# A change to a kernel

A Trainium2 kernel in Tile. Each change is traced through the code before it is run; then its result is given, and at the end why.

## The inputs

From the reference program:

~~~python
D_MODEL = 1024
BATCH = 1
SEQ = 512
DEPTH = 2
DEC_BATCH = 1
DEC_SEQ = 256
PAST_LEN = 128
GRID_W = 64
HEAD_DIM = 64
NA_HEADS = 8
NA_WIDTH = NA_HEADS * HEAD_DIM
NA_WIN_H_MAX = 8
NA_WIN_W = 16
GQA_Q_HEADS = 8
GQA_KV_HEADS = 2
GQA_Q_WIDTH = GQA_Q_HEADS * HEAD_DIM
GQA_KV_WIDTH = GQA_KV_HEADS * HEAD_DIM
ROPE_AXIS_DIM = HEAD_DIM // 2
ROPE_THETA = 10000.0
Q_BLOCK = 128
EPS = 1e-6
IN_SPLITS = (NA_WIDTH, NA_WIDTH, NA_WIDTH, NA_WIDTH,
             GQA_Q_WIDTH, GQA_KV_WIDTH, GQA_KV_WIDTH, GQA_Q_WIDTH,
             D_MODEL, D_MODEL)
D_IN = sum(IN_SPLITS)
kernel_name = "hybrid_natten_gqa_axial_encoder"
_drawn_inputs = setup_inputs
def setup_inputs(seed: int = 0) -> dict:
    key = jax.random.key(seed)
    ks = jax.random.split(key, 16)
    f32 = jnp.float32
    d = D_MODEL
    nrm = lambda k, shape: jax.random.normal(k, shape, dtype=f32)
    return {
        "x_prompt": nrm(ks[0], (BATCH, SEQ, d)),
        "x_sample": nrm(ks[1], (DEC_BATCH, DEC_SEQ, d)),
        "c_prompt": nrm(ks[2], (BATCH, d)),
        "c_sample": nrm(ks[3], (DEC_BATCH, d)),
        "norm_g": 1.0 + 0.02 * nrm(ks[4], (DEPTH, d)),
        "w_ada": nrm(ks[5], (DEPTH, d, 3 * d)) * (0.5 * d ** -0.5),
        "b_ada": 0.01 * nrm(ks[6], (DEPTH, 3 * d)),
        "w_in": nrm(ks[7], (DEPTH, d, D_IN)) * d ** -0.5,
        "b_gate": 0.01 * nrm(ks[8], (DEPTH, 2 * d)),
        "rpb": 0.02 * nrm(ks[9], (DEPTH, NA_HEADS, 2 * NA_WIN_H_MAX - 1, 2 * NA_WIN_W - 1)),
        "q_norm_g": 1.0 + 0.02 * nrm(ks[10], (DEPTH, HEAD_DIM)),
        "k_norm_g": 1.0 + 0.02 * nrm(ks[11], (DEPTH, HEAD_DIM)),
        "w_pa": nrm(ks[12], (DEPTH, NA_WIDTH, d)) * NA_WIDTH ** -0.5,
        "w_pb": nrm(ks[13], (DEPTH, GQA_Q_WIDTH, d)) * GQA_Q_WIDTH ** -0.5,
        "w_out": nrm(ks[14], (DEPTH, d, d)) * d ** -0.5,
        "final_g": 1.0 + 0.02 * nrm(ks[15], (d,)),
    }
def setup_inputs(seed=0):
    import zlib
    import numpy as np
    out = dict(_drawn_inputs(seed))
    spreads = {}
    factors = {'norm_g': 8.0,
     'b_ada': 8.0,
     'b_gate': 8.0,
     'rpb': 8.0,
     'q_norm_g': 8.0,
     'k_norm_g': 8.0,
     'final_g': 2.847}
    for name, (base, spread) in spreads.items():
        noise = np.random.default_rng([zlib.crc32(name.encode()), seed]).standard_normal(out[name].shape)
        drawn = base * np.exp(spread * noise) if base else spread * noise
        out[name] = __import__('jax').numpy.asarray(drawn.astype(out[name].dtype))
    for name, factor in factors.items():
        out[name] = (out[name] * factor).astype(out[name].dtype)
    return out
~~~

## The kernel

This version passes the check below. Parts that the changes do not touch are left out, as marked.

~~~python
from contextlib import ExitStack
import concourse.bass as bass
import concourse.tile as tile
from concourse import mybir
from concourse._compat import with_exitstack
F32 = mybir.dt.float32
F32R = mybir.dt.float32r
BF16 = mybir.dt.bfloat16
I32 = mybir.dt.int32
AF = mybir.ActivationFunctionType
ALU = mybir.AluOpType
AX = mybir.AxisListType
D = 1024
KC = 8
NP = 512
NS = 256
NT = NP + NS
DEPTH = 2
EPS = 1e-6
# ... lines 20 to 26 stand in the diff
    hidp = ctx.enter_context(tc.tile_pool(name="hidp", bufs=1))
    wp = ctx.enter_context(tc.tile_pool(name="wp", bufs=2))
    vp = ctx.enter_context(tc.tile_pool(name="vp", bufs=2))
    genp = ctx.enter_context(tc.tile_pool(name="genp", bufs=1))
    ppool = ctx.enter_context(tc.tile_pool(name="ppool", bufs=4))
    ptp = ctx.enter_context(tc.tile_pool(name="ptp", bufs=2))
    up = ctx.enter_context(tc.tile_pool(name="up", bufs=1))
    bmp = ctx.enter_context(tc.tile_pool(name="bmp", bufs=2))
    smp = ctx.enter_context(tc.tile_pool(name="smp", bufs=6))
    drp = ctx.enter_context(tc.tile_pool(name="drp", bufs=1, space=bass.MemoryType.DRAM))
    ps_acc = ctx.enter_context(tc.tile_pool(name="ps_acc", bufs=3, space=bass.MemoryType.PSUM))
    ps_s = ctx.enter_context(tc.tile_pool(name="ps_s", bufs=2, space=bass.MemoryType.PSUM))
    ps_t = ctx.enter_context(tc.tile_pool(name="ps_t", bufs=2, space=bass.MemoryType.PSUM))
    ps_o = ctx.enter_context(tc.tile_pool(name="ps_o", bufs=1, space=bass.MemoryType.PSUM))
    ident = const.tile([128, 128], F32, name="ident")
    ones = const.tile([128, 128], F32, name="ones")
    masks = const.tile([128, 4, 256], BF16, name="masks")
    vecs = const.tile([128, 120], F32, name="vecs")
    cst = const.tile([128, 160], F32R, name="cst")
    csil = const.tile([128, 3, 16], F32, name="csil")
    ada_sc = const.tile([128, 8, 2], F32, name="ada_sc")
    ada_t = {}
    for l in range(DEPTH):
        for k in ("a", "shift", "gate"):
            ada_t[l, k] = const.tile([128, 8, 2], F32, name=f"ada_{k}{l}")
    bgh = const.tile([128, 32], F32, name="bgh")
    def v_c():
        return vecs[:, 0:16]
    def v_ng(l):
        return vecs[:, 16 + 8 * l:24 + 8 * l]
    def v_bada(l, s):
        o = 32 + 24 * l + 8 * s
        return vecs[:, o:o + 8]
    v_fg = vecs[:, 112:120]
    def pitch(ap):
        return ap.ap[0]
    def mm(out, lhsT, rhs, start, stop):
        T.matmul(out=out, lhsT=lhsT, rhs=rhs, start=start, stop=stop, skip_group_check=True)
    free = [f"g{i}" for i in range(NGEN)]
    owner = {}
    def galloc(shape, dtype, name):
        tag = free.pop(0)
        t = genp.tile(shape, dtype, tag=tag, name=name)
        owner[id(t)] = (tag, t)
        return t
    def gfree(t):
        tag, _ = owner.pop(id(t))
        free.append(tag)
    step_no = [0]
    later = {}
# ... lines 77 to 82 stand in the diff
        for fn in later.pop(step_no[0], []):
            fn()
    def slot_one():
        for fn in slots.pop(0):
            fn()
    def step(fn):
        fn()
        step_no[0] += 1
        run_later()
        if slots:
            credit[0] += rate[0]
            while credit[0] >= 1.0 and slots:
                credit[0] -= 1.0
# ... lines 96 to 101 stand in the diff
            run_later()
    raws = {}
    wts = {}
    n_half = wst.shape[0]
    loaded = [0]
    def w_load(upto):
        while loaded[0] < min(upto, n_half):
            i = loaded[0]
            r = wp.tile([128, 1024], F32, tag="raw", name="raw")
            S.dma_start(out=r, in_=wst[i])
            raws[i] = r
            loaded[0] += 1
    chunk_of = {}
    pos = [0]
    splits = []
    def plan_chunk(name, nh):
        chunk_of[name] = (pos[0], nh)
        for k in range(nh):
            splits.append((name, k))
        pos[0] += nh
    done_split = [0]
    def split_one():
# ... lines 124 to 127 left out
        w_load(i + 1)
        if k == 0:
            wts[name] = (
# ... lines 131 to 133 left out
        hi, lo = wts[name]
        r = raws.pop(i)
        rv = r.rearrange("p (k n) -> p k n", k=4)
        h = hi[:, 4 * k:4 * k + 4, :]
        A.activation(out=h, in_=rv, func=AF.Copy)
        V.tensor_sub(out=lo[:, 4 * k:4 * k + 4, :], in0=rv, in1=h.bitcast(F32))
        done_split[0] += 1
        w_load(i + 3)
    def need_split(name):
        a, n = chunk_of[name]
        while done_split[0] < a + n:
            split_one()
    def ahead(name, at):
        a, n = chunk_of[name]
        nxt = a + n
        if done_split[0] <= nxt + 1 and done_split[0] >= nxt and nxt < len(splits):
            nm = splits[nxt][0]
            nn = chunk_of[nm][1]
            if done_split[0] < nxt + nn:
                split_one()
    hid = {}
    def make_hid(l, xs):
        rb = rms_bc(xs)
        pend = []
        for k in range(KC):
            x = xs[k]
            hi = hidp.tile([128, NT], F32R, tag=f"hh{k}", name=f"hh{k}")
            lo = hidp.tile([128, NT], F32R, tag=f"hl{k}", name=f"hl{k}")
            t1 = galloc([128, NT], F32, "t1")
            for g, (o, n) in enumerate(((0, NP), (NP, NS))):
                V.scalar_tensor_tensor(
                    out=t1[:, o:o + n], in0=x[:, o:o + n], scalar=ada_t[l, "a"][:, k, g:g + 1],
                    in1=rb[g], op0=ALU.mult, op1=ALU.mult)
                A.activation(out=hi[:, o:o + n], in_=t1[:, o:o + n], func=AF.Identity,
                             bias=ada_t[l, "shift"][:, k, g:g + 1])
            pend.append((k, t1, hi, lo))
            if len(pend) > 1:
                hid_lo(l, *pend.pop(0))
            hid[k] = (hi, lo)
        hid_lo(l, *pend.pop(0))
    def hid_lo(l, k, t1, hi, lo):
        for g, (o, n) in enumerate(((0, NP), (NP, NS))):
            V.scalar_tensor_tensor(
                out=lo[:, o:o + n], in0=t1[:, o:o + n], scalar=ada_t[l, "shift"][:, k, g:g + 1],
                in1=hi[:, o:o + n].bitcast(F32), op0=ALU.add, op1=ALU.subtract)
        gfree(t1)
    sq_state = {}
    def sumsq_add(k, x):
        if k == 0:
            a = galloc([128, NT], F32, "ssq")
            sq_state["a"] = a
            A.activation(out=a, in_=x, func=AF.Square)
        else:
            q = galloc([128, NT], F32, "sq")
            A.activation(out=q, in_=x, func=AF.Square)
            V.tensor_add(out=sq_state["a"], in0=sq_state["a"], in1=q)
            gfree(q)
    def newton(x, n):
        y = smp.tile([128, n], F32, tag=f"ny{n}", name="ny", bufs=1)
        a = smp.tile([128, n], F32, tag=f"na{n}", name="na", bufs=1)
        V.tensor_scalar(out=y.bitcast(I32), in0=x.bitcast(I32), scalar1=1, scalar2=None,
# ... lines 195 to 256 stand in the diff
        def mms(out, i, k, st):
            hh, hl = hid[k]
            sl = slice(128 * i, 128 * i + 128)
            mm(out, hh[:, sl], hi[:, k, :], st, False)
            mm(out, hh[:, sl], lo[:, k, :], False, False)
            mm(out, hl[:, sl], hi[:, k, :], False, k == KC - 1)
        if kouter:
            accs = [ps_acc.tile([128, 2, 256], F32, tag="acc", name="acct") for _ in range(3)]
            for k in range(KC):
                def f(k=k):
                    for i in range(6):
                        mms(accs[i // 2][:, i % 2, :], i, k, k == 0 and i % 2 == 0)
                    if k in (2, 4):
                        ahead(name, k)
                step(f)
# ... lines 272 to 275 left out
        for b in range(3):
            for j in range(4):
                def f(b=b, j=j):
                    if j == 0:
                        cur[b] = ps_acc.tile([128, 2, 256], F32, tag="acc", name="acct")
# ... lines 281 to 288 left out
    def feat_chunk(name, src, nk, evac, ksteps=2):
        need_split(name)
        hi, lo = wts.pop(name)
        cur = {}
        per = ksteps
        def mms(out, m, g, k, st):
            xh, xl = src[k]
            sl = slice(0, NP) if g == 0 else slice(NP, NT)
            ms = slice(128 * m, 128 * m + 128)
            mm(out, hi[:, k, ms], xh[:, sl], st, False)
            mm(out, hi[:, k, ms], xl[:, sl], False, False)
            mm(out, lo[:, k, ms], xh[:, sl], False, k == nk - 1)
        cnt = [0]
        for g in range(2):
            for m in range(2):
                kk = per * (1 + g)
                for k0 in range(0, nk, kk):
                    def f(g=g, m=m, k0=k0, kk=kk):
                        if k0 == 0:
                            if g == 0:
                                cur[m, 0] = ps_acc.tile([128, NP], F32, tag="acc", name="accp")
                            elif m == 0:
                                s_ = ps_acc.tile([128, 2, NS], F32, tag="acc", name="accs")
                                cur[0, 1] = s_[:, 0, :]
                                cur[1, 1] = s_[:, 1, :]
                        for k in range(k0, k0 + kk):
                            mms(cur[m, g], m, g, k, k == 0 and (g == 0 or m == 0))
                        if k0 + kk == nk:
                            if g == 0:
                                evac(m, 0, cur[m, 0])
                            elif m == 1:
# ... lines 320 to 326 left out
    def evac_v(v4, b, acc):
        tiles = slice(2 * b, 2 * b + 2)
# ... lines 329 to 334 left out
        src = acc.rearrange("p t (r e d) -> p (t r) e d", e=2, d=64)
        A.activation(out=hi_o, in_=src, func=AF.Copy)
        V.tensor_sub(out=lo_o, in0=src, in1=hi_o.bitcast(F32))
    def evac_q(Q, hp, src, sl, fold=False, scale=0.125):
# ... lines 339 to 346 left out
        for s, a, b in pieces:
            h, lo = Q[p0:p0 + 64, a:b], Q[p1:p1 + 64, a:b]
            if fold and a == 0:
                h = h.rearrange("p (s n) -> p s n", s=2)
                lo = lo.rearrange("p (s n) -> p s n", s=2)
# ... lines 352 to 357 left out
        A.activation(out=h, in_=src[p0:p0 + 64], func=AF.Copy)
        A.activation(out=Kh[p1:p1 + 64, sl], in_=src[p0:p0 + 64], func=AF.Copy)
        V.tensor_sub(out=Kl[p0:p0 + 64, sl], in0=src[p0:p0 + 64], in1=h.bitcast(F32))
        V.tensor_sub(out=Kl[p1:p1 + 64, sl], in0=src[p0:p0 + 64], in1=h.bitcast(F32))
# ... lines 362 to 365 left out
        A.activation(out=tmp[p0:p0 + 64, 0:n], in_=op[p1:p1 + 64, 0:n], func=AF.Copy, scale=0.5)
        V.scalar_tensor_tensor(out=dst[p0:p0 + 64, o:o + n], in0=op[p0:p0 + 64, 0:n], scalar=0.5,
                               in1=tmp[p0:p0 + 64, 0:n], op0=ALU.mult, op1=ALU.add)
    def evac_pt(t):
        h = ptp.tile([128, 2, 256], F32R, tag="pth", name="pth")
        lo = ptp.tile([128, 2, 256], F32R, tag="ptl", name="ptl")
        A.activation(out=h, in_=t, func=AF.Copy)
        V.tensor_sub(out=lo, in0=t, in1=h.bitcast(F32))
        return h, lo
    def bm_build(l, h):
        U = up.tile([128, 1184], F32, tag="u", name="u")
        base = rpb[l, h]
        S.dma_start(out=U[:, 0:473], in_=bass.AP(base.tensor, base.offset + 236, [[15, 16], [1, 8], [1, 473]]))
        S.dma_start(out=U[:, 474:474 + 709], in_=bass.AP(base.tensor, base.offset, [[15, 32], [1, 4], [1, 709]]))
# ... lines 380 to 385 left out
        def add(o, mk, u, r):
# ... lines 387 to 396 left out
    def na_slots(l, h, base, Q, Kh, Kl, v4, dst, on_done, first):
        st = {}
# ... lines 399 to 439 left out
        def trans(w):
# ... lines 441 to 445 left out
            else:
                for q in range(2):
                    blk = 2 * w + q
                    if blk in (0, 3):
                        src = p_of(0, 0 if blk == 0 else 1)
# ... lines 451 to 499 left out
    def gqa_slots(base, h, Q, Kh, Kl, vg, dst, on_done):
        st = {}
# ... lines 502 to 523 left out
        def exps(i):
            sp, ss = st["s", i]
            P = ppool.tile([128, 512], F32, tag="p", name="gp")
            if i < 4:
                A.activation(out=P, in_=sp, func=AF.Exp, bias=ss[:, 0:1], accum_out=ss[:, 2:3])
            else:
                for j in range(2):
                    A.activation(out=P[:, 256 * j:256 * j + 256], in_=sp[:, 256 * j:256 * j + 256], func=AF.Exp,
                                 bias=ss[:, j:j + 1], accum_out=ss[:, 2 + j:3 + j])
            st["p", i] = P
        def norm(i):
            _, ss = st.pop(("s", i))
# ... lines 536 to 539 left out
            for j in range(n):
                V.tensor_scalar(out=P[:, w * j:w * j + w], in0=P[:, w * j:w * j + w],
                                scalar1=ss[:, 4 + j:5 + j], scalar2=None, op0=ALU.mult)
        def trans(half, w):
            t = ps_t.tile([128, 2, 256], F32, tag="t", name="gtp")
            for q in range(2):
                for j in range(2):
                    if half < 2:
                        b = 2 * w + q
                        src = st["p", 2 * half + j][:, 128 * b:128 * b + 128]
                    else:
                        src = st["p", 4][:, 256 * j + 128 * q:256 * j + 128 * q + 128]
                    T.transpose(t[:, q, 128 * j:128 * j + 128], src, ident)
            st["t", half, w] = t
        def ev(half, w):
            st["pt", half, w] = evac_pt(st.pop(("t", half, w)))
        def pv(half):
            o = ps_o.tile([128, NP], F32, tag="o", name="go")
            nb = 4 if half < 2 else 2
            n = 0
            for b in range(nb):
                for pt in st["pt", half, b // 2]:
                    mm(o[:, 0:256], vg[:, (b if half < 2 else 4 + b), vi, :], pt[:, b % 2, :], n == 0, n == 2 * nb - 1)
                    n += 1
            st["o", half] = o
        def ov(half):
            evac_o(dst, hp, st.pop(("o", half)), 256 * half, 256)
        for i, k in enumerate((0, 1, 2, 3, 8)):
# ... lines 568 to 579 left out
        at(10, lambda: ev(1, 1))
        at(11, lambda: pv(1))
        at(12, lambda: ov(1))
        at(12, lambda: trans(2, 0))
        at(13, lambda: ev(2, 0))
        at(14, lambda: pv(2))
        at(15, lambda: ov(2))
        at(9, on_done)
    bms = {}
    slots_abs = []
    def push_slots(upto=None):
        n = len(slots_abs) if upto is None else min(upto, len(slots_abs))
        while pushed[0] < n:
            slots.append(slots_abs[pushed[0]])
            pushed[0] += 1
# ... lines 595 to 602 stand in the diff
        order += [("za", l, 0), ("za", l, 1)]
# ... lines 604 to 621 stand in the diff
    todo = list(order)
    def nxt(name):
        assert todo.pop(0) == name, name
    with tc.manual_schedule():
        A.dma_start(out=vecs, in_=vec)
        A.dma_start(out=ident, in_=eye)
        V.memset(ones, 1.0)
# ... lines 629 to 637 stand in the diff
        V.scalar_tensor_tensor(out=u, in0=th, scalar=1.0, in1=v_c(), op0=ALU.add, op1=ALU.mult)
        V.tensor_scalar(out=cs, in0=u, scalar1=0.5, scalar2=None, op0=ALU.mult)
        c4 = cst[:, 0:32].rearrange("p (k f) -> p k f", f=4)
        csv = cs.rearrange("p (k g) -> p k g", g=2)
# ... lines 642 to 661 stand in the diff
                cell = {}
                def evv(b, acc):
                    if not cell:
                        cell[0] = vp.tile([128, 6, 4, 128], F32R, tag="v", name="v4")
                    evac_v(cell[0], b, acc)
                token_chunk(("va", l, i), evv, kouter)
                v4s[i] = cell[0]
            va(0, True)
            va(1, False)
            oa = {}
            slots_abs.clear()
            pushed[0] = 0
            slot_base = 0
            for p in range(4):
                nxt(("pair", l, p))
                Qs = [galloc([128, NT], F32R, "Q") for _ in range(2)]
                Khs = [galloc([128, NT], F32R, "Kh") for _ in range(2)]
                Kls = [galloc([128, NT], F32R, "Kl") for _ in range(2)]
# ... lines 680 to 686 left out
                feat_chunk(("pair", l, p), hid, KC, evp)
                oa[p] = galloc([128, NT], F32, "oa")
                for hp in range(2):
                    h = 2 * p + hp
                    def dn(hp=hp, Qs=Qs, Khs=Khs, Kls=Kls):
                        gfree(Qs[hp])
                        gfree(Khs[hp])
                        gfree(Kls[hp])
# ... lines 695 to 697 left out
            gn = galloc([128, 4, 64], F32, "gn")
            S.dma_start(out=gn, in_=gain[l].unsqueeze(0).to_broadcast([128, 4, 64]))
            tr = galloc([128, 6, 2, 64], F32, "tr")
            S.dma_start(out=tr, in_=trig)
            tabs = []
            for w in range(2):
                tb = galloc([128, 6, 2, 64], F32, "tab")
                for s in range(2):
                    V.tensor_mul(out=tb[:, :, s, :], in0=tr[:, :, s, :],
                                 in1=gn[:, 2 * w + s].unsqueeze(1).to_broadcast([128, 6, 64]))
                tabs.append(tb)
            gfree(gn)
            gfree(tr)
            GQ = [None] * 8
            GK = []
            def rope_evac(nh, tab, cell, b, acc):
                w = 64 * nh
                src = acc[:, :, 0:w].rearrange("p t (h d) -> p t h d", d=64)
                if not cell:
                    cell["r"] = [galloc([128, 3, 256], F32, "rr") for _ in range(2 if nh == 4 else 1)]
                    cell["ss"] = smp.tile([128, 6, nh], F32, tag=f"qss{nh}", name="qss", bufs=2)
                r, ss = cell["r"], cell["ss"]
                t1 = galloc([128, 2, nh, 64], F32, "rt1")
                t2 = galloc([128, 2, nh, 64], F32, "rt2")
                sq = galloc([128, 2, nh, 64], F32, "rsq")
                A.activation(out=sq, in_=src, func=AF.Square)
                for j in range(2):
                    i = 2 * b + j
                    cb = tab[:, i, 0, :].unsqueeze(1).to_broadcast([128, nh, 64])
                    V.tensor_mul(out=t1[:, j], in0=src[:, j], in1=cb)
                    for e in range(2):
                        sb = tab[:, i, 1, 32 * e:32 * e + 32].unsqueeze(1).to_broadcast([128, nh, 32])
# ... lines 730 to 732 left out
                    dst = r[i // 3][:, i % 3, :] if nh == 4 else r[0][:, i // 2, w * (i % 2):w * (i % 2) + w]
# ... lines 734 to 739 left out
            def rope_finish(nh, cell):
# ... lines 741 to 745 left out
                for i in range(6):
                    w = 64 * nh
                    dst = r[i // 3][:, i % 3, :] if nh == 4 else r[0][:, i // 2, w * (i % 2):w * (i % 2) + w]
# ... lines 749 to 752 left out
            def qb(i):
                nxt(("qb", l, i))
                cell = {}
# ... lines 756 to 778 left out
            cell = {}
            vg = vp.tile([128, 6, 4, 128], F32R, tag="v", name="vg")
            GK = []
            def kv_evac(b, acc):
# ... lines 783 to 785 left out
                src = acc[:, :, 128:256].rearrange("p t (k d) -> p t k d", d=64)
                for e in range(2):
                    hi = bass.AP(base.tensor, base.offset + 192 * e, [pp, [512, 2], [256, 2], [1, 64]])
                    lo = bass.AP(base.tensor, base.offset + 64 + 64 * e, [pp, [512, 2], [256, 2], [1, 64]])
# ... lines 790 to 794 left out
            def ktr():
# ... lines 796 to 803 left out
                for t_ in cell["r"]:
                    gfree(t_)
                for t_ in tabs:
                    gfree(t_)
# ... lines 808 to 811 left out
            def zev(m, o, zt, chunk, ps, g):
                c, n = RNG[g]
                sl = slice(c, c + n)
                k = 2 * chunk + m
                src = o[k]
                if g == 0:
                    zt[m] = galloc([128, NT], F32, "zt")
                z = zt[m]
                A.activation(out=z[:, sl], in_=ps, func=AF.Tanh, scale=0.5)
                V.scalar_tensor_tensor(out=z[:, sl], in0=z[:, sl], scalar=1.0, in1=ps, op0=ALU.add, op1=ALU.mult)
                if g == 1:
                    def fin():
                        hi = galloc([128, NT], F32R, "zh")
                        lo = galloc([128, NT], F32R, "zl")
                        G.tensor_mul(out=z, in0=z, in1=src)
                        gfree(src)
                        o.pop(k)
                        A.activation(out=hi, in_=z, func=AF.Copy)
                        V.tensor_sub(out=lo, in0=z, in1=hi.bitcast(F32))
                        gfree(z)
                        oaz[k] = (hi, lo)
                    defer(1 + 2 * m, fin)
            def zchunk(kind, o, need):
                for i in range(2):
                    nxt((kind, l, i))
                    zt = {}
                    feat_chunk((kind, l, i), hid, KC, lambda m, g, ps: zev(m, o, zt, i, ps, g))
                flush_later()
            while slots and len(slots_abs) - pushed[0] + len(slots) > 0 and slots:
# ... lines 841 to 845 left out
            for h in range(8):
                if h % 2 == 0:
                    pr = h // 2
                    def alloc_ob(pr=pr):
                        ob[pr] = galloc([128, NT], F32, "ob")
                    while len(slots_abs) <= 12 * h:
                        slots_abs.append([])
                    slots_abs[12 * h].insert(0, alloc_ob)
                def gdn(h=h):
                    gfree(GQ[h])
                    if h % 4 == 3:
                        gfree(GK[h // 4][0])
                        gfree(GK[h // 4][1])
                class Lazy:
                    def __init__(self, pr):
                        self.pr = pr
                    def __getitem__(self, ix):
                        return ob[self.pr][ix]
                gqa_slots(12 * h, h, GQ[h], GK[h // 4][0], GK[h // 4][1], vg, Lazy(h // 2), gdn)
            push_slots()
            mrg = {}
            merged = {}
            rate[0] = len(slots) / 60.0
            for br, (gk, pk) in enumerate((("ga", "pa"), ("gb", "pb"))):
                if br == 1:
                    while slots:
                        slot_one()
# ... lines 873 to 882 stand in the diff
                    def gev(m, g, ps):
                        c, n = RNG[g]
                        bc = 16 * l + 8 * br + 2 * i + m
                        if g == 0:
                            ths[m] = galloc([128, NT], F32, "th")
# ... lines 888 to 896 stand in the diff
                        k = 2 * i + m
                        t = ths[m]
                        V.scalar_tensor_tensor(out=t[:, c:c + n], in0=t[:, c:c + n], scalar=1.0, in1=ps,
                                               op0=ALU.add, op1=ALU.mult)
                        if g == 1:
                            if br == 0:
                                mrg[k] = t
                            else:
                                def fin():
                                    a = mrg.pop(k)
                                    G.tensor_add(out=t, in0=t, in1=a)
                                    gfree(a)
                                    if k >= 6:
                                        hi = hidp.tile([128, NT], F32R, tag=f"hh{k}", name="mh")
                                        lo = hidp.tile([128, NT], F32R, tag=f"hl{k}", name="ml")
                                    else:
                                        hi = galloc([128, NT], F32R, "mh")
                                        lo = galloc([128, NT], F32R, "ml")
                                    A.activation(out=hi, in_=t, func=AF.Copy)
                                    V.tensor_sub(out=lo, in0=t, in1=hi.bitcast(F32))
                                    gfree(t)
                                    merged[k] = (hi, lo)
                                defer(1 + m, fin)
                    feat_chunk((pk, l, i), oaz, 4, yev)
                if br == 1:
                    flush_later()
                for hi, lo in oaz.values():
                    gfree(hi)
                    gfree(lo)
            xn_tiles = [vp.tile([128, 4, NT], F32, tag="v", name="xn") for _ in range(2)]
            xn = [xn_tiles[k // 4][:, k % 4, :] for k in range(KC)]
            xdn = drp.tile([D, NT], F32, name=f"xd{l}")
            xsrc = xT if l == 0 else xd
            res = {}
            def ld(k):
                if k < KC:
                    res[k] = galloc([128, NT], F32, "res")
                    S.dma_start(out=res[k], in_=xsrc[128 * k:128 * k + 128, :])
            ld(0)
            ld(1)
            for i in range(4):
                nxt(("wo", l, i))
                def wev(m, g, ps):
                    c, n = RNG[g]
                    k = 2 * i + m
                    V.scalar_tensor_tensor(out=xn[k][:, c:c + n], in0=ps, scalar=ada_t[l, "gate"][:, k, g:g + 1],
                                           in1=res[k][:, c:c + n], op0=ALU.mult, op1=ALU.add)
                    if g == 1:
                        gfree(res.pop(k))
                        sumsq_add(k, xn[k])
                        if l + 1 < DEPTH:
# ... lines 948 to 960 stand in the diff
        for k in range(KC):
            y = galloc([128, NT], F32, "y")
            for g, (c, n) in enumerate(RNG):
                V.scalar_tensor_tensor(out=y[:, c:c + n], in0=xs[k][:, c:c + n], scalar=v_fg[:, k:k + 1],
                                       in1=rb[g], op0=ALU.mult, op1=ALU.mult)
            S.dma_start(out=yT[128 * k:128 * k + 128, :], in_=y)
            gfree(y)
def _layout(inputs):
    import ml_dtypes
    import numpy as np
    f = np.float32
    g = {k: np.asarray(v) for k, v in inputs.items()}
    def to_T(x, rows):
        cols = x.shape[0] // rows
        return x.reshape(rows, cols, D).transpose(1, 0, 2).reshape(rows * cols, D).T
    xT = np.concatenate([to_T(g["x_prompt"][0], 8), to_T(g["x_sample"][0], 4)], axis=1)
    w_in, w_ada = g["w_in"], g["w_ada"]
    offs = np.cumsum([0, 512, 512, 512, 512, 512, 128, 128, 512, 1024, 1024])
    qa, ka, va, za, qb, kb, vb, zb, ga, gb = [slice(offs[i], offs[i + 1]) for i in range(10)]
    perm = np.concatenate([np.arange(0, 16), np.arange(32, 48), np.arange(16, 32), np.arange(48, 64)])
    def halves(w):
        k = w.shape[0] // 512
        return [w[512 * i:512 * i + 512].reshape(4, 128, 256).transpose(1, 0, 2).reshape(128, 1024) for i in range(k)]
    def hperm(w):
        n = w.shape[1] // 64
        return w.reshape(w.shape[0], n, 64)[:, :, perm].reshape(w.shape[0], n * 64)
# ... lines 987 to 1000 stand in the diff
            st += halves(np.concatenate([cols(w, qa, p, 128), cols(w, ka, p, 128)], axis=1))
        for i in range(2):
            st += halves(hperm(cols(w, qb, i)))
        st += halves(np.concatenate([hperm(w[:, kb]), w[:, vb]], axis=1))
        for i in range(2):
            st += halves(cols(w, za, i))
        for i in range(4):
            st += halves(cols(w, ga, i))
# ... lines 1009 to 1030 stand in the diff
    cT = c.reshape(2, 8, 128).transpose(2, 1, 0).reshape(128, 16)
    vec = np.concatenate(
        [cT] + [col(g["norm_g"][l]) for l in range(DEPTH)] + [col(g["b_ada"][l]) for l in range(DEPTH)]
        + [col(g["b_gate"][l]) for l in range(DEPTH)] + [col(g["final_g"])], axis=1)
    par = np.concatenate([perm[32:], perm[:32]])
    gain = np.stack([np.stack([g["q_norm_g"][l][perm], g["q_norm_g"][l][par],
                               g["k_norm_g"][l][perm], g["k_norm_g"][l][par]]) for l in range(DEPTH)])
    inv = f(10000.0) ** (-np.arange(0, 32, 2, dtype=f) / f(32))
    p = np.arange(512)
    s = np.arange(256)
    row = np.concatenate([p % 8, s % 4]).astype(f)
    colv = np.concatenate([p // 8, s // 4]).astype(f)
    ang = np.concatenate([row[:, None] * inv, colv[:, None] * inv], axis=1).astype(f)
    cs, sn = np.cos(ang).astype(f), np.sin(ang).astype(f)
    trig = np.stack([np.concatenate([cs, cs], axis=1), np.concatenate([-sn, sn], axis=1)], axis=1)
    trig = trig.reshape(6, 128, 2, 64).transpose(1, 0, 2, 3)
    NEG = -1e30
    mask = np.full((128, 4, 256), NEG, dtype=f)
    q = np.arange(128)
    key = np.arange(256)
    qc, kc = q // 8, key // 8
    o = kc[None, :] - qc[:, None] - 8
    mask[:, 0][(o >= -8) & (o <= 7)] = 0
    mask[:64, 1, 0:128] = 0
    mask[64:, 1, 128:256] = 0
    for t in range(2):
        cc = 32 * t + q // 4
        c0 = np.clip(cc - 8, 0, 48)
        kk = key // 4
        ok = (kk[None, :] >= c0[:, None]) & (kk[None, :] < c0[:, None] + 16)
        mask[:, 2 + t][ok] = 0
    mask = mask.astype(ml_dtypes.bfloat16)
    r = g["rpb"]
# ... lines 1064 to 1072 stand in the diff
    from concourse.bass_utils import run_bass_kernel_spmd
    arrays = _layout(inputs)
    nc = bacc.Bacc("TRN2", target_bir_lowering=False, num_devices=1, dynamic_dma_scratch_size=1024)
    args = [
        nc.dram_tensor(f"in_{n}", arrays[n].shape, mybir.dt.from_np(arrays[n].dtype), kind="ExternalInput").ap()
        for n in _INS
    ]
    args.append(nc.dram_tensor("out_y", (D, NT), F32, kind="ExternalOutput").ap())
    with tile.TileContext(nc) as tc:
        trunk(tc, *args)
    r = run_bass_kernel_spmd(nc, [{f"in_{n}": arrays[n] for n in _INS}], core_ids=[0])
    y = r.results[0]["out_y"]
    def back(t, rows):
        cols = t.shape[1] // rows
        return np.ascontiguousarray(t.T.reshape(cols, rows, D).transpose(1, 0, 2).reshape(1, rows * cols, D))
    return back(y[:, :NP], 8), back(y[:, NP:], 4)
~~~

## The check

Each version is built for the chip and then run in the instruction-level simulator with its race detector on. The run must end, and the outputs must be finite and agree with the reference within bounds. A version can fail by a data race, a semaphore race, a deadlock, NaN or inf, wrong values, a read of memory that it has not written, or a refusal by the build. The simulator fills memory that was never written with NaN and refuses most reads of bytes that still belong to an earlier tile. Tile gives a tile its slot at its first write; tiles of one tag take their slots in the order in which the code first writes them, while other ready work may be reordered; a deadlock over slots is found when the kernel is built.

## Change 1, to the kernel above

~~~diff
--- before.py
+++ after.py
@@ -20,7 +20,7 @@
 NGEN = 24
 RPB_LEN = 1184
 @with_exitstack
-def trunk(ctx: ExitStack, tc: tile.TileContext, xT, wst, vec, gain, trig, mask, eye, rpb, yT):
+def trunk(ctx: ExitStack, tc: tile.TileContext, xT, wst, wad, vec, gain, trig, mask, eye, rpb, yT):
     nc = tc.nc
     A, V, G, T, S = nc.scalar, nc.vector, nc.gpsimd, nc.tensor, nc.sync
     const = ctx.enter_context(tc.tile_pool(name="const", bufs=1))
@@ -77,6 +77,9 @@
     slots = []
     credit = [0.0]
     rate = [1.0]
+    side = []
+    scredit = [0.0]
+    srate = [0.5]
     def defer(k, fn):
         later.setdefault(step_no[0] + k, []).append(fn)
     def run_later():
@@ -96,6 +99,16 @@
                 slot_one()
         else:
             credit[0] = 0.0
+        if side:
+            scredit[0] += srate[0]
+            while scredit[0] >= 1.0 and side:
+                scredit[0] -= 1.0
+                side_one()
+        else:
+            scredit[0] = 0.0
+    def side_one():
+        for fn in side.pop(0):
+            fn()
     def flush_later():
         while later:
             step_no[0] += 1
@@ -195,62 +208,126 @@
                         op0=ALU.logical_shift_right)
         V.tensor_scalar(out=y.bitcast(I32), in0=y.bitcast(I32), scalar1=-1, scalar2=0x5F3759DF,
                         op0=ALU.mult, op1=ALU.add)
-        for _ in range(4):
-            V.tensor_mul(out=a, in0=y, in1=y)
+        for _ in range(3):
+            V.scalar_tensor_tensor(out=a, in0=y, scalar=-0.5, in1=y, op0=ALU.mult, op1=ALU.mult)
             V.tensor_mul(out=a, in0=a, in1=x)
-            V.tensor_scalar(out=a, in0=a, scalar1=-0.5, scalar2=1.5, op0=ALU.mult, op1=ALU.add)
-            V.tensor_mul(out=y, in0=y, in1=a)
+            V.scalar_tensor_tensor(out=y, in0=a, scalar=1.5, in1=y, op0=ALU.add, op1=ALU.mult)
         return y
+    fill = []
+    def filler(n):
+        for _ in range(n):
+            if fill:
+                for fn in fill.pop(0):
+                    fn()
     def rms_bc(xs):
         acc = sq_state.pop("a")
+        filler(3)
         ps = ps_t.tile([128, 6], F32, tag="t", name="ssps")
         for i in range(6):
             mm(ps[:, i:i + 1], acc[:, 128 * i:128 * i + 128], ones[:, 0:1], i == 0, i == 5)
+        filler(5)
         ms = smp.tile([128, 6], F32, tag="ms", name="ms")
         V.tensor_scalar(out=ms, in0=ps, scalar1=1.0 / D, scalar2=EPS, op0=ALU.mult, op1=ALU.add)
         gfree(acc)
         r = newton(ms, 6)
         dg = galloc([128, 6, 128], F32, "dg")
         rb = [ps_s.tile([128, NP], F32, tag="s", name="rbp"), ps_s.tile([128, NS], F32, tag="s", name="rbs")]
-        for i in range(6):
-            V.tensor_scalar(out=dg[:, i, :], in0=ident, scalar1=r[:, i:i + 1], scalar2=None, op0=ALU.mult)
+        V.tensor_mul(out=dg, in0=ident.unsqueeze(1).to_broadcast([128, 6, 128]),
+                     in1=r.unsqueeze(2).to_broadcast([128, 6, 128]))
+        filler(3)
         for i in range(6):
             o = rb[0][:, 128 * i:128 * i + 128] if i < 4 else rb[1][:, 128 * i - 512:128 * i - 384]
             mm(o, ones, dg[:, i, :], i in (0, 4), i in (3, 5))
         gfree(dg)
         return rb
-    ada_ps = {}
-    def ada_chunk(l, sec, i):
-        name = ("ada", l, sec, i)
-        need_split(name)
-        hi, lo = wts.pop(name)
-        acc = ps_acc.tile([128, 256], F32, tag="acc", name="adap")
-        for k in range(KC):
-            mm(acc, cst[:, 4 * k:4 * k + 128], hi[:, k, :], k == 0, False)
-            mm(acc, cst[:, 4 * k:4 * k + 128], lo[:, k, :], False, k == KC - 1)
+    ada_idx = {}
+    ada_cols = {}
+    def ada_fin(l, sec):
+        key = ("shift", "a", "gate")[sec]
+        dst = ada_t[l, key]
+        cols, n = ada_cols.pop((l, sec))
+        if n == 4:
+            V.tensor_add(out=ada_sc, in0=cols[:, :, 0:2], in1=cols[:, :, 2:4])
+            src = ada_sc
+        else:
+            src = cols[:, :, 0:2]
+        b = v_bada(l, sec).unsqueeze(2).to_broadcast([128, 8, 2])
+        if sec == 0:
+            V.tensor_add(out=dst, in0=src, in1=b)
+            return
+        V.tensor_add(out=ada_sc, in0=src, in1=b)
+        if sec == 1:
+            gg = v_ng(l).unsqueeze(2).to_broadcast([128, 8, 2])
+            V.scalar_tensor_tensor(out=dst, in0=ada_sc, scalar=1.0, in1=gg, op0=ALU.add, op1=ALU.mult)
+        else:
+            V.tensor_scalar(out=dst, in0=ada_sc, scalar1=0.5, scalar2=None, op0=ALU.mult)
+    def ada_rows(l, sec, i, acc, n):
         rows = smp.tile([4, 256], F32, tag="rows", name="rows", bufs=1)
-        A.activation(out=rows, in_=acc[0:4, :], func=AF.Copy)
+        A.activation(out=rows[0:n, :], in_=acc[0:n, :], func=AF.Copy)
+        return rows
+    def ada_col(l, sec, i, rows, n):
         if i == 0:
-            ada_ps[0] = const.tile([128, 8, 4], F32, tag="adacols", name="adacols", bufs=2)
-        cols = ada_ps[0]
+            ada_cols[l, sec] = (const.tile([128, 8, 4], F32, tag="adacols", name="adacols", bufs=2), n)
+        cols = ada_cols[l, sec][0]
         pt = ps_t.tile([128, 2, 4], F32, tag="t", name="adat")
         for m in range(2):
-            T.transpose(pt[:, m, :], rows[:, 128 * m:128 * m + 128], ident[0:4, 0:4])
-        V.tensor_copy(out=cols[:, 2 * i:2 * i + 2, :], in_=pt)
+            T.transpose(pt[:, m, 0:n], rows[0:n, 128 * m:128 * m + 128], ident[0:n, 0:n])
+        V.tensor_copy(out=cols[:, 2 * i:2 * i + 2, 0:n], in_=pt[:, :, 0:n])
         if i == 3:
-            key = ("shift", "a", "gate")[sec]
-            dst = ada_t[l, key]
-            V.tensor_add(out=ada_sc, in0=cols[:, :, 0:2], in1=cols[:, :, 2:4])
-            b = v_bada(l, sec).unsqueeze(2).to_broadcast([128, 8, 2])
-            if sec == 1:
-                V.tensor_add(out=ada_sc, in0=ada_sc, in1=b)
-                gg = v_ng(l).unsqueeze(2).to_broadcast([128, 8, 2])
-                V.scalar_tensor_tensor(out=dst, in0=ada_sc, scalar=1.0, in1=gg, op0=ALU.add, op1=ALU.mult)
-            elif sec == 0:
-                V.tensor_add(out=dst, in0=ada_sc, in1=b)
+            ada_fin(l, sec)
+    def ada_slots(l, sec, split, alloc, free_, ahead_):
+        out = [[] for _ in range(16 + ahead_ + 4)]
+        raw = {}
+        hl = {}
+        cell = {}
+        n = 4 if split else 2
+        def load(k):
+            raw[k] = alloc("raw", [128, 2, 256], F32)
+            S.dma_start(out=raw[k], in_=wad[l, sec, k])
+        def cut(k):
+            h = alloc("hi", [128, 2, 256], F32R)
+            lo = alloc("lo", [128, 2, 256], F32R)
+            A.activation(out=h, in_=raw[k], func=AF.Copy)
+            V.tensor_sub(out=lo, in0=raw[k], in1=h.bitcast(F32))
+            free_(raw.pop(k))
+            hl[k] = (h, lo)
+        def mul(k):
+            i, q = divmod(k, 4)
+            if q == 0:
+                cell[i] = ps_o.tile([128, 256], F32, tag="o", name="adap")
+            acc = cell[i]
+            for j in range(2):
+                kc = 2 * q + j
+                if split:
+                    h, lo = hl[k]
+                    mm(acc, cst[:, 4 * kc:4 * kc + 128], h[:, j, :], kc == 0, False)
+                    mm(acc, cst[:, 4 * kc:4 * kc + 128], lo[:, j, :], False, kc == KC - 1)
+                else:
+                    mm(acc[0:2, :], csil[:, 2, 2 * kc:2 * kc + 2], raw[k][:, j, :], kc == 0, kc == KC - 1)
+            if split:
+                for t in hl.pop(k):
+                    free_(t)
             else:
-                V.tensor_add(out=ada_sc, in0=ada_sc, in1=b)
-                V.tensor_scalar(out=dst, in0=ada_sc, scalar1=0.5, scalar2=None, op0=ALU.mult)
+                free_(raw.pop(k))
+        def rows_(i):
+            cell[i, "r"] = ada_rows(l, sec, i, cell.pop(i), n)
+        def col_(i):
+            ada_col(l, sec, i, cell.pop((i, "r")), n)
+        for k in range(16):
+            out[k].append(lambda k=k: load(k))
+            if split:
+                out[k + ahead_ - 1].append(lambda k=k: cut(k))
+            out[k + ahead_].append(lambda k=k: mul(k))
+            if k % 4 == 3:
+                out[k + ahead_ + 1].append(lambda k=k: rows_(k // 4))
+                out[k + ahead_ + 2].append(lambda k=k: col_(k // 4))
+        return out
+    def pool_alloc(kind, shape, dtype):
+        if kind == "raw":
+            return ppool.tile(shape, dtype, tag="p", name="adaraw")
+        return ptp.tile(shape, dtype, tag="pth" if kind == "hi" else "ptl", name="adasplit")
+    def gen_alloc(kind, shape, dtype):
+        return galloc(shape, dtype, "ada" + kind)
     def token_chunk(name, evac, kouter=False):
         need_split(name)
         hi, lo = wts.pop(name)
@@ -595,8 +672,6 @@
     pushed = [0]
     order = []
     for l in range(DEPTH):
-        if l == 0:
-            order += [("ada", 0, 1, i) for i in range(4)] + [("ada", 0, 0, i) for i in range(4)]
         order += [("va", l, 0), ("va", l, 1)]
         order += [("pair", l, p) for p in range(4)]
         order += [("qb", l, 0), ("qb", l, 1), ("kvb", l)]
@@ -604,18 +679,9 @@
         for i in range(4):
             order += [("ga", l, i), ("pa", l, i)]
         order += [("zb", l, 0), ("zb", l, 1)]
-        if l == 0:
-            order += [("ada", 0, 2, i) for i in range(4)]
-        nl = l + 1
-        ad = [("ada", nl, s, i) for s in (1, 0) for i in range(4)] if nl < DEPTH else []
         for i in range(4):
-            order += [("gb", l, i)] + ad[0:1] + [("pb", l, i)]
-            ad = ad[1:]
-        for i in range(4):
-            order += [("wo", l, i)] + ad[0:1]
-            ad = ad[1:]
-        if nl < DEPTH:
-            order += [("ada", nl, 2, i) for i in range(4)]
+            order += [("gb", l, i), ("pb", l, i)]
+        order += [("wo", l, i) for i in range(4)]
     for nm in order:
         plan_chunk(nm, 1 if nm[0] in ("pa", "pb") else 2)
     assert pos[0] == n_half, (pos[0], n_half)
@@ -629,9 +695,6 @@
         V.memset(cst.bitcast(F32), 0.0)
         xs_tiles = [vp.tile([128, 4, NT], F32, tag="v", name="x0") for _ in range(2)]
         xs = [xs_tiles[k // 4][:, k % 4, :] for k in range(KC)]
-        w_load(2)
-        for i in range(2):
-            A.dma_start(out=xs_tiles[i], in_=xT[512 * i:512 * i + 512].rearrange("(k p) n -> p k n", p=128))
         A.dma_start(out=masks, in_=mask)
         th, u, cs = csil[:, 0], csil[:, 1], csil[:, 2]
         A.activation(out=th, in_=v_c(), func=AF.Tanh, scale=0.5)
@@ -642,20 +705,31 @@
         V.tensor_copy(out=c4[:, :, 0:2], in_=csv)
         V.tensor_sub(out=c4[:, :, 2:4], in0=csv, in1=c4[:, :, 0:2].bitcast(F32))
         V.tensor_scalar(out=bgh, in0=vecs[:, 80:112], scalar1=0.5, scalar2=None, op0=ALU.mult)
-        for s in (1, 0):
-            for i in range(4):
-                nxt(("ada", 0, s, i))
-                ada_chunk(0, s, i)
-                if s == 0:
-                    for k in (2 * i, 2 * i + 1):
-                        sumsq_add(k, xs[k])
+        start = ada_slots(0, 1, False, gen_alloc, gfree, 8)
+        more = ada_slots(0, 0, False, gen_alloc, gfree, 8)
+        for i, sl in enumerate(more):
+            while len(start) <= i + 16:
+                start.append([])
+            start[i + 16] += sl
+        k = 0
+        for i, sl in enumerate(start):
+            for fn in sl:
+                fn()
+            if i == 4:
+                A.dma_start(out=xs_tiles[0], in_=xT[0:512].rearrange("(k p) n -> p k n", p=128))
+            if i == 12:
+                A.dma_start(out=xs_tiles[1], in_=xT[512:1024].rearrange("(k p) n -> p k n", p=128))
+            if i >= 14 and i % 2 == 0 and k < KC:
+                sumsq_add(k, xs[k])
+                k += 1
+        side.extend(ada_slots(0, 2, True, pool_alloc, lambda t: None, 3))
         xd = None
         for l in range(DEPTH):
+            w_load(1)
+            need_split(("va", l, 0))
             make_hid(l, xs)
-            if l:
-                for i in range(4):
-                    nxt(("ada", l, 2, i))
-                    ada_chunk(l, 2, i)
+            while fill:
+                filler(1)
             v4s = {}
             def va(i, kouter):
                 nxt(("va", l, i))
@@ -873,10 +947,10 @@
                     rate[0] = 1.0
                     oaz = {}
                     zchunk("zb", ob, None)
-                    if l == 0:
-                        for i in range(4):
-                            nxt(("ada", 0, 2, i))
-                            ada_chunk(0, 2, i)
+                    if l + 1 < DEPTH:
+                        for s_ in (1, 0):
+                            side.extend(ada_slots(l + 1, s_, True, pool_alloc, lambda t: None, 3))
+                        srate[0] = len(side) / 100.0
                 for i in range(4):
                     nxt((gk, l, i))
                     ths = {}
@@ -888,9 +962,6 @@
                         A.activation(out=ths[m][:, c:c + n], in_=ps, func=AF.Tanh, scale=0.5,
                                      bias=bgh[:, bc:bc + 1])
                     feat_chunk((gk, l, i), hid, KC, gev)
-                    if br == 1 and l + 1 < DEPTH:
-                        nxt(("ada", l + 1, 1, i))
-                        ada_chunk(l + 1, 1, i)
                     nxt((pk, l, i))
                     def yev(m, g, ps):
                         c, n = RNG[g]
@@ -948,13 +1019,16 @@
                             S.dma_start(out=xdn[128 * k:128 * k + 128, :], in_=xn[k])
                         ld(k + 2)
                 feat_chunk(("wo", l, i), merged, KC, wev)
-                if l + 1 < DEPTH:
-                    nxt(("ada", l + 1, 0, i))
-                    ada_chunk(l + 1, 0, i)
             for k, (hi, lo) in merged.items():
                 if k < 6:
                     gfree(hi)
                     gfree(lo)
+            while side:
+                side_one()
+            if l + 1 < DEPTH:
+                fill.extend(ada_slots(l + 1, 2, False, gen_alloc, gfree, 10))
+                for _ in range(10):
+                    filler(1)
             xs = xn
             xd = xdn
         rb = rms_bc(xs)
@@ -987,14 +1061,8 @@
     def cols(w, sl, i, n=256):
         return w[:, sl][:, n * i:n * i + n]
     st = []
-    def ada(l, s, i):
-        st.extend(halves(w_ada[l][:, 1024 * s + 256 * i:1024 * s + 256 * i + 256]))
     for l in range(DEPTH):
         w = w_in[l]
-        if l == 0:
-            for s in (1, 0):
-                for i in range(4):
-                    ada(0, s, i)
         for i in range(2):
             st += halves(cols(w, va, i))
         for p in range(4):
@@ -1009,22 +1077,13 @@
             st += halves(g["w_pa"][l][:, 256 * i:256 * i + 256])
         for i in range(2):
             st += halves(cols(w, zb, i))
-        if l == 0:
-            for i in range(4):
-                ada(0, 2, i)
         for i in range(4):
             st += halves(cols(w, gb, i))
-            if l + 1 < DEPTH:
-                ada(l + 1, 1, i)
             st += halves(g["w_pb"][l][:, 256 * i:256 * i + 256])
         for i in range(4):
             st += halves(g["w_out"][l][:, 256 * i:256 * i + 256])
-            if l + 1 < DEPTH:
-                ada(l + 1, 0, i)
-        if l + 1 < DEPTH:
-            for i in range(4):
-                ada(l + 1, 2, i)
     wst = np.stack(st)
+    wad = w_ada.reshape(DEPTH, 4, 2, 128, 3, 4, 256).transpose(0, 4, 5, 1, 3, 2, 6).reshape(DEPTH, 3, 16, 128, 2, 256)
     def col(v):
         return v.reshape(-1, 128).T
     c = np.stack([g["c_prompt"][0], g["c_sample"][0]])
@@ -1064,9 +1123,9 @@
     flat = r.transpose(0, 1, 3, 2).reshape(DEPTH, 8, 31 * 15)
     rp = np.zeros((DEPTH, 8, RPB_LEN), dtype=f)
     rp[:, :, 820 - 464:820 + 1] = flat[:, :, ::-1]
-    arrays = dict(xT=xT, wst=wst, vec=vec, gain=gain, trig=trig, mask=mask, eye=np.eye(128, dtype=f), rpb=rp)
+    arrays = dict(xT=xT, wst=wst, wad=wad, vec=vec, gain=gain, trig=trig, mask=mask, eye=np.eye(128, dtype=f), rpb=rp)
     return {k: np.ascontiguousarray(v) for k, v in arrays.items()}
-_INS = ["xT", "wst", "vec", "gain", "trig", "mask", "eye", "rpb"]
+_INS = ["xT", "wst", "wad", "vec", "gain", "trig", "mask", "eye", "rpb"]
 def kernel(**inputs):
     import numpy as np
     import concourse.bacc as bacc
~~~

### Trace

1. Hunks in order.
 - Signature gains `wad`.
 - `side`, `scredit`, `srate` are added; `step` now runs `side_one`.
 - `newton` uses 3 rounds.
 - `filler` goes into `rms_bc`; `dg` is built by one broadcast multiply.
 - `ada_chunk` becomes `ada_fin`, `ada_rows`, `ada_col`, `ada_slots`. Tags touched: `p`, `pth`, `ptl`, the `g*` tags, PSUM `o` and `t`, `rows`, `adacols`.
 - `order` and `_layout` lose the ada halves.
 - A new prologue loop moves the x DMAs.
 - Side work runs in layer 0 and in branch 1; `fill` runs at the layer end.
 - `need_split` runs before `make_hid`.
 - `wad` is laid out and added to `_INS`.

2. Layout of `wad`. The reshape gives (l, q=4, j=2, p=128, sec=3, i=4, 256) and the transpose gives (l, sec, i, q, p, j, 256), so the joined index is 4i+q. `divmod(k, 4)` yields i, q, and `kc = 2*q+j` is row block 128·kc+p. For k=0 this is rows 0..255; for k=15, i=3 and rows 768..1023. The DMA shape [128,2,256] matches the tile. The argument order of `_INS` matches the signature.

3. Weight stream. `order` is now va, pair, qb, kvb, za, ga/pa, zb, gb/pb, wo; `_layout` drops the same ada entries from both layers, so the `pos[0] == n_half` assertion still balances. The early `w_load(2)` is gone; `w_load(1)` and `split_one`'s `w_load(i + 1)` load before the read. At `w_load(i + 3)` tile i has been popped and i+1, i+2 are held: two `raw` slots with bufs=2.

4. Unsplit matmul. `csil[:, 2, 2*kc:2*kc+2]` is fp32 [128,2], written before as `cs` in (k g) order; `raw[k][:, j, :]` is fp32 [128,256]. Both sit in SBUF at partition 0. The output `acc[0:2, :]` is 1 KiB per partition, in one bank. kc=0 starts and kc=7 stops. Do unwritten rows get read? `acc[0:n, :]`, `rows[0:n]`, `ident[0:n, 0:n]` and `cols[:, :, 0:2]` all stay inside n=2. The split form reads `cst` up to column 28+128=156 of 160, and the memset covers all of it.

5. Slot list bounds: length 16+ahead+4, last index 15+ahead+2. Every lambda binds `k=k`. With ahead 8: load(0) in slot 0, mul(0) in 8, mul(3) in 11, rows_(0) in 12, mul(4) also in 12. Which comes first? Iteration k=3 appends rows_ before iteration k=4 appends mul, so the sole `o` bank is read before its next claim. For the joined lists, slot 24 holds rows_(3) of section 1 and then mul(0) of section 0, because `start[i + 16] += sl` appends after.

6. Prologue. At most 8 raws, `ssq` and `sq` are live out of 24 tags. Both `a` and `shift` of layer 0 are finished by slot 41.

7. `newton`: a = -0.5y², times x, then (a+1.5)·y is the old step. The magic-number start is off by about 3e-2, then 2e-3, 5e-6, and rounding. The broadcast `dg` equals ident times r per i, with two SBUF inputs at partition 0.

8. Layer 0 side work, the serious question: it shares `p`, `pth`, `ptl` and the single `o` bank with attention. Does it hold a slot while attention needs it? With srate 0.5, side slot s runs at step 2(s+1). The steps are va0 8, va1 12, pair 0 12, so attention slots can begin at step 33. Load(15) is slot 15, step 32, ahead of every attention `p` tile. Cut(15) is slot 17, step 36, and mul(15) is slot 18, step 38. rows_(3), which frees `o`, is slot 19, step 40. An attention PV written before step 40 would claim `o` while the ada sum still holds it, and the sum's later readers come after in program order. Attention slot j runs at step 33+j, so the danger is j at or below 7.

9. The NA slot positions are in left-out lines. The visible NA work has bias tables by DMA, transposes and copies before PV, so a PV at a late slot is plausible but not shown. The printed GQA order does put PV(1) at slot 11. For j of 6 or 7 the sum's last matmul is already issued, and only the ACT copy remains. This point stays open, not proven as a fault.

10. `pth`/`ptl`: the last cut is at step 36, attention slot 3, before a normalised P can plausibly be transposed. col_(3) at step 42 takes a `t` tile and releases it with the adjacent copy, so it does not keep one of the two banks.

11. Layer 1 shift and scale. Before `side.extend` the code runs `while slots: slot_one()`, so attention is empty and `p`, `pth`, `ptl`, `o` belong to ada only. 46 slots at 0.46 per step take 100 steps, against gb 48 + pb 24 + wo 48 = 120. `while side` drains any rest before `make_hid(1)`. For raws, load(s) comes after cut(s-2) in the slot: at most 2 of 4 are held. For hi/lo, mul(s-3) precedes cut(s-2) in the slot, within 2 slots.

12. Layer 1 gate through `fill`: ten raws after `merged` is freed, plus `ssq`, `dg`, and two `t1`: well below 24. `rms_bc` holds one `t` bank (`ssps`) over `filler(5)`, slots 13..17, which contain only col_(0) at slot 15; that uses the second bank. `filler(3)` then runs col_(1) at 19. The `o` bank has no other user here. The loop `while fill` ends it before wo of layer 1 reads `gate`.

13. Layer 0 `gate` is finished at side slot 20, step 42, long before wo. `ada_sc`, `rows` and `cols` have one ada section active at a time, since col_(3) of one section precedes col_(0) of the next.

14. Weighing: layouts, counts and tag lifetimes close. The riskiest access is the ada accumulation in `ps_o` beside the first NA head. Its last reader falls at step 40 against an attention start at step 33; `while slots: slot_one()` closes the later use, while the early one rests on unseen lines. No failure follows from the printed code, so the forecast is a pass, with a slot deadlock as the alternative.

Verdict before the run: it passes the check (chance of passing: 68 in 100).

### Result

The version passed the check.

## Why change 1 passed

A near version deadlocked:

~~~text
DeadlockException: Deadlock detected!
Tile raw_7256 (needed by I-7257, InstDMACopy from kernel.py::124) is waiting for a slot of tag 'raw' (without tag= or offset=, a tile's tag is its name) of pool 'wp' (bufs=2); all of that tag's slots are held by raw_6898, raw_6922.
Tile rbs_7077 (needed by I-7096, InstMatmult from kernel.py::64) is waiting for a slot of tag 's' of pool 'ps_s' (bufs=2); all of that tag's slots are held by adap_7081, rbp_7076.
If the tiles on a line above must be live at the same time, raise bufs= for their tag or give some of them another tag.
  line 1140, in kernel: with tile.TileContext(nc) as tc:
~~~

From that version to this one:

~~~diff
--- before.py
+++ after.py
@@ -295,5 +295,5 @@
             i, q = divmod(k, 4)
             if q == 0:
-                cell[i] = ps_s.tile([128, 256], F32, tag="s", name="adap")
+                cell[i] = ps_o.tile([128, 256], F32, tag="o", name="adap")
             acc = cell[i]
             for j in range(2):
~~~

The place that the message points to is `rms_bc` for layer 1, with the unsplit gate section in `fill`.

`ahead_` is 10. Slots 0 to 9 run at the layer end, 10 to 12 and 13 to 17 before the `rb` tiles, and 18 to 20 in the last `filler(3)`. Slot 18 runs `rows_(1)` and then mul(8), which opens the accumulator for i=2. mul(11) is slot 21 and its `rows_` slot 22, both left to `while fill`, after `make_hid` has read `rb`. One ada accumulator is therefore open across both `rb` matmul groups.

In the near version it sat in `ps_s`, which has 2 slots. The message names them as held by `adap_7081` and `rbp_7076`, with `rbs_7077` waiting. The `rbs` matmul stands ahead of mul(11) in PE order, and the `rbp` readers in `make_hid` alternate with readers of `rbs` on VectorE, so neither slot comes free. The stuck `raw` load is likely a consequence further down the queues.

The line `cell[i] = ps_o.tile([128, 256], F32, tag="o", name="adap")` takes the open sum out of that pool. No PV is written in this stretch, and `rows_(1)` is appended before mul(8), so the single `o` slot suffices.

The rule, from the message and the code: tiles live together must not outnumber their tag's slots when the release stands, in an engine's fixed order, behind the waiting write or behind an instruction that depends on it.

On a chip. No chip run of this version is shown, and a pass in the simulator leaves that open.

The trace in hindsight. The forecast was right. Step 12 covers the place of the near version's fault with "The `o` bank has no other user here", and its slot walk (13 to 17, col_(1) at 19) recounts correctly. Of the PSUM tags it walked slot by slot only `t`, and it did not note that the i=2 sum stays open across the `rb` matmuls, the fact on which the near version broke.

Step 14 put the greatest risk at the first NA head; the near version's message lies in `rms_bc` instead. Steps 9 and 10 rested on left-out NA slots and on "plausible". The pass settles that doubt for the build and simulator: no slot deadlock arises there.

To carry over. When work cut into slots is interleaved with another routine, find which accumulator is still open at each cut, and count it with that routine's tiles of the same PSUM tag until the open one's last reader is issued.
